# A change to a kernel

A Trainium2 kernel in raw Bass. Each change is traced through the code before it is run; then its result is given, and at the end why.

## The inputs

From the reference program:

~~~python
D_MODEL = 1024
BATCH = 1
SEQ = 256
DEPTH = 1
RNN_WIDTH = 1024
RNN_BLOCKS = 16
RNN_BLOCK_DIM = RNN_WIDTH // RNN_BLOCKS
CONV_WIDTH = 4
LRU_C = 8.0
N_HEADS = 8
HEAD_DIM = 128
ATTN_WIDTH = N_HEADS * HEAD_DIM
ROPE_DIM = HEAD_DIM // 4
ROPE_THETA = 500000.0
MOBA_BLOCK = 256
MOBA_TOPK = 3
Q_CHUNK = 256
N_EXPERTS = 32
TOP_K = 4
D_EXPERT = 1024
SWIGLU_LIMIT = 7.0
SWIGLU_ALPHA = 1.702
EXPERT_ROWS = 256
EPS = 1e-6
NEG = -1e30
kernel_name = 'hybrid_rglru_moba_moe'
_drawn_inputs = setup_inputs
def setup_inputs(seed: int = 0) -> dict:
    key = jax.random.key(seed)
    ks = jax.random.split(key, 21)
    f32 = jnp.float32
    def nrm(k, shape, scale):
        return jax.random.normal(k, shape, f32) * scale
    in_cols = 2 * RNN_WIDTH + 3 * ATTN_WIDTH + 2 * D_MODEL
    u = jax.random.uniform(ks[9], (DEPTH, RNN_WIDTH), f32, minval=0.9, maxval=0.999)
    s_lam = u ** (1.0 / LRU_C)
    return {
        'x': nrm(ks[0], (BATCH, SEQ, D_MODEL), 1.0),
        'norm_mix_g': 1.0 + nrm(ks[1], (DEPTH, D_MODEL), 0.02),
        'w_in': nrm(ks[2], (DEPTH, D_MODEL, in_cols), D_MODEL ** -0.5),
        'conv_w': nrm(ks[3], (DEPTH, CONV_WIDTH, RNN_WIDTH), CONV_WIDTH ** -0.5),
        'conv_b': nrm(ks[4], (DEPTH, RNN_WIDTH), 0.01),
        'lru_wx': nrm(ks[5], (DEPTH, RNN_BLOCKS, RNN_BLOCK_DIM, RNN_BLOCK_DIM), RNN_BLOCK_DIM ** -0.5),
        'lru_bx': nrm(ks[6], (DEPTH, RNN_WIDTH), 0.01),
        'lru_wa': nrm(ks[7], (DEPTH, RNN_BLOCKS, RNN_BLOCK_DIM, RNN_BLOCK_DIM), RNN_BLOCK_DIM ** -0.5),
        'lru_ba': nrm(ks[8], (DEPTH, RNN_WIDTH), 0.01),
        'lru_a_param': jnp.log(s_lam) - jnp.log1p(-s_lam),
        'w_proj_rnn': nrm(ks[10], (DEPTH, RNN_WIDTH, D_MODEL), RNN_WIDTH ** -0.5),
        'w_proj_attn': nrm(ks[11], (DEPTH, ATTN_WIDTH, D_MODEL), ATTN_WIDTH ** -0.5),
        'w_out': nrm(ks[12], (DEPTH, D_MODEL, D_MODEL), D_MODEL ** -0.5),
        'norm_ffn_g': 1.0 + nrm(ks[13], (DEPTH, D_MODEL), 0.02),
        'router_w': nrm(ks[14], (DEPTH, D_MODEL, N_EXPERTS), D_MODEL ** -0.5),
        'router_b': nrm(ks[15], (DEPTH, N_EXPERTS), 0.01),
        'expert_w_gu': nrm(ks[16], (DEPTH, N_EXPERTS, D_MODEL, 2 * D_EXPERT), D_MODEL ** -0.5),
        'expert_b_gu': nrm(ks[17], (DEPTH, N_EXPERTS, 2 * D_EXPERT), 0.01),
        'expert_w_down': nrm(ks[18], (DEPTH, N_EXPERTS, D_EXPERT, D_MODEL), D_EXPERT ** -0.5),
        'expert_b_down': nrm(ks[19], (DEPTH, N_EXPERTS, D_MODEL), 0.01),
        'norm_final_g': 1.0 + nrm(ks[20], (D_MODEL,), 0.02),
    }
def setup_inputs(seed=0):
    import zlib
    import numpy as np
    out = dict(_drawn_inputs(seed))
    spreads = {}
    factors = {'lru_bx': 21.683,
     'lru_ba': 34.255,
     'expert_b_gu': 8.0,
     'expert_b_down': 8.0,
     'norm_final_g': 8.727,
     'router_b': 2.706}
    for name, (base, spread) in spreads.items():
        noise = np.random.default_rng([zlib.crc32(name.encode()), seed]).standard_normal(out[name].shape)
        drawn = base * np.exp(spread * noise) if base else spread * noise
        out[name] = __import__('jax').numpy.asarray(drawn.astype(out[name].dtype))
    for name, factor in factors.items():
        out[name] = (out[name] * factor).astype(out[name].dtype)
    return out
~~~

## The kernel

This version passes the check below. Parts that the changes do not touch are left out, as marked.

~~~python
from contextlib import ExitStack
import numpy as np
import concourse.bass as bass
from concourse import mybir
D = 1024
T = 256
P = 128
KT = D // P
TT = T // P
H = 8
N_E = 32
TOP_K = 4
SLOTS = 64
PASSES = T // SLOTS
PER_PASS = N_E + 1
HALF = D // 2
EPS = 1e-6
NEG = -1e30
ROPE = 32
LRU_C = 8.0
WARM = 36
LIMIT = 7.0
ALPHA = 1.702
CONV = 4
LAND = 2
STEPS = 22
RING = 6
LAST_ROWS = ((0, 2), (2, 3), (3, 4))
N_BLK = 20
PIECES = 4
LOW, HIGH = -3.0e38, 3.0e38
# ... lines 32 to 37 stand in the diff
    ALU, ACT, AX = mybir.AluOpType, mybir.ActivationFunctionType, mybir.AxisListType
    ds = bass.ds
    SCALE = float(P) ** -0.5
    ctx = ExitStack()
    with ctx:
        def sb(name, shape, dt=f32):
            return ctx.enter_context(nc.sbuf_tensor(name, shape, dt))
        def sem(name):
            return ctx.enter_context(nc.semaphore(name))
        KB = 1024
        slab0 = -(-nc.sbuf_base // 32) * 32
        sb("slab", [P, 219 * KB // 4])
        def at(name, kb, shape, dt=f32):
            return nc.alloc_sbuf_tensor_at(name, shape, dt, offset=slab0 + int(kb * KB))
# ... lines 52 to 66 left out
        v_sb = at("v_sb", 184, [P, 4 * D])[:, :].rearrange("p (t c) -> p t c", t=TT)[:, :, 0:D]
        z_x, z_gate = at("z_x", 128, [P, KT, T]), at("z_gate", 136, [P, KT, T])
        z_gr, z_ga = at("z_gr", 144, [P, TT, D]), at("z_ga", 152, [P, TT, D])
        o_lo = at("o_lo", 128, [P, KT, T], f32r)
        xs = at("xs", 168, [P, TT, D])
        rot = [at("rot_q", 144, [ROPE, H, T]), at("rot_k", 152, [ROPE, H, T])]
        mix_hi, mix_lo = at("mix_hi", 168, [P, KT, T], f32r), at("mix_lo", 176, [P, KT, T], f32r)
        x1T, hn = at("x1T", 184, [P, KT, T]), at("hn", 168, [P, TT, D])
        wx_bd, wa_bd = at("wx_bd", 184, [P, KT, P]), at("wa_bd", 192, [P, KT, P])
        cos_t, sin_t = at("cos_t", 188, [ROPE, T]), at("sin_t", 189, [ROPE, T])
        causal = at("causal", 191, [P, P])
        sq_out = at("sq_out", 192, [P, TT, D], bf16)
# ... lines 79 to 86 stand in the diff
        xg = at("xg", 176, [P, 512])
        sel_g = [at(f"sel_g{i}", 178 + i, [P, TT, P]) for i in range(2)]
        sel = [at(f"sel{i}", 180 + i / 4, [P, TT, SLOTS], bf16) for i in range(2)]
        bsel = [at(f"bsel{i}", 199.3125 + i / 4, [P, SLOTS]) for i in range(2)]
        dn_last = [at(f"dn_last{h}", 16 * h, [P, DN_RUN, D]) for h in range(2)]
        actT_last, y_last = at("actT_last", 176, [P, 4, P]), at("y_last", 170, [P, 512])
        y_hold = at("y_hold", 168, [P, 4, HALF])
        squares = at("squares", 184, [P, TT, D], bf16)
        fin = at("fin", 188, [P, TT, D])
        part = [at(f"part{i}", 184 + 4 * i, [P, TT, D], bf16) for i in range(3)]
        b4 = at("b4", 196, [P, HALF])
        bdn4, gT4 = at("bdn4", 200, [P, HALF]), at("gT4", 202, [P, T])
        sel0 = at("sel0", 181, [P, TT, SLOTS])
# ... lines 100 to 109 left out
        ident = sb("ident", [P, P])
        tri = sb("tri", [P, P], bf16)
        ones = sb("ones", [P, P], bf16)
        iota = sb("iota", [P, SLOTS])
# ... lines 114 to 117 left out
        ss3, rstd3 = stat[:, 8:10], stat[:, 10:12]
        negm, gsum, rsum = stat[:, 12:14], stat[:, 14:16], stat[:, 16:18]
        mx = stat[:, 18:22].rearrange("p (b t) -> p b t", b=2)
        sm = stat[:, 22:26].rearrange("p (b t) -> p b t", b=2)
        cmax = stat[0:1, 26:27]
        spare = stat[:, 27:28]
        eps = stat[:, 28:29]
        cneg, cpos = stat[:, 32:40], stat[:, 40:48]
        spu = stat[:, 48:56]
        sp2 = stat[:, 56:64]
        ss2p = stat[:, 64:68].rearrange("p (t n) -> p t n", t=TT)
        cnt_i = sb("cnt_i", [1, 1], i32)
# ... lines 130 to 139 stand in the diff
        w_landed = [sem(f"w_landed{i}") for i in range(LAND)]
# ... lines 141 to 147 stand in the diff
        rot_landed = [sem("rotq_landed"), sem("rotk_landed")]
        consts_ready, bd_zeroed, pool_step = sem("consts_ready"), sem("bd_zeroed"), sem("pool_step")
        iota_ready, zrow_ready = sem("iota_ready"), sem("zrow_ready")
        bias_ready, dve_step = sem("bias_ready"), sem("dve_step")
        ss_ready, var_ready, sd_ready, xs_ready = (sem(n) for n in ("ss_ready", "var_ready", "sd_ready", "xs_ready"))
        xT_filled, xT_ready = sem("xT_filled"), sem("xT_ready")
        xT_hi = sem("xT_hi")
        ss1_ready, xs1_ready = sem("ss1_ready"), sem("xs1_ready")
        absap_ready, expap_ready, cc_ready = sem("absap_ready"), sem("expap_ready"), sem("cc_ready")
        xc_ready, rope_done = sem("xc_ready"), sem("rope_done")
        gates_filled, gates_read, tanh_done, a_ready = (sem(n) for n in (
            "gates_filled", "gates_read", "tanh_done", "a_ready"))
        zsig_ready, sxc_ready, a2_ready, m2_ready, mult_ready, gelu_ready, hg_ready, hghi_ready, hglo_ready = (
            sem(n) for n in ("zsig_ready", "sxc_ready", "a2_ready", "m2_ready", "mult_ready", "gelu_ready",
                             "hg_ready", "hghi_ready", "hglo_ready"))
        s_filled, negmax_ready, p_exp, p_ready = (sem(n) for n in (
            "s_filled", "negmax_ready", "p_exp", "p_ready"))
        pT_filled, pT_ready, o_filled, ohi_ready, o_ready = (sem(n) for n in (
            "pT_filled", "pT_ready", "o_filled", "ohi_ready", "o_ready"))
        mixr_done, mixsum_ready, mixT_filled, mixhi_ready, mix_ready = (sem(n) for n in (
            "mixr_done", "mixsum_ready", "mixT_filled", "mixhi_ready", "mix_ready"))
        first_half = sem("first_half")
        x1_ready, ss2_ready, var2_ready, sd2_ready, rstd2_ready, hn_ready = (sem(n) for n in (
            "x1_ready", "ss2_ready", "var2_ready", "sd2_ready", "rstd2_ready", "hn_ready"))
        x1T_filled, x1T_ready, x1T_last, rw_scaled, sel0_ready = (sem(n) for n in (
            "x1T_filled", "x1T_ready", "x1T_last", "rw_scaled", "sel0_ready"))
        part0_ready, rest_ready, part1_ready, parts_ready = (sem(n) for n in (
            "part0_ready", "rest_ready", "part1_ready", "parts_ready"))
        lg_filled, negm_ready, ex_ready, mask_ready, pos_filled, pos_ready = (sem(n) for n in (
            "lg_filled", "negm_ready", "ex_ready", "mask_ready", "pos_filled", "pos_ready"))
        gates_ready, count_ready, gT_filled, gT_ready, y_opened = (sem(n) for n in (
            "gates_ready", "count_ready", "gT_filled", "gT_ready", "y_opened"))
        sel_ready, gathered, xg_ready = sem("sel_ready"), sem("gathered"), sem("xg_ready")
        gu_used, dn_used, gu_read = sem("gu_used"), sem("dn_used"), sem("gu_read")
        wT_filled, wT_ready, glu_ready, sig_ready, t_ready, act_ready = (sem(n) for n in (
            "wT_filled", "wT_ready", "glu_ready", "sig_ready", "t_ready", "act_ready"))
        actT_filled, actT_ready, y_ready = sem("actT_filled"), sem("actT_ready"), sem("y_ready")
        added, held = sem("added"), sem("held")
        last_landed = [sem(f"last_landed{i}") for i in range(4)]
        moe_done, ss3_ready, sd3_ready, fin_ready = (sem(n) for n in (
            "moe_done", "ss3_ready", "sd3_ready", "fin_ready"))
        w_gu_rows = w_gu.rearrange("l e k n -> (l e k) n")
        w_dn_rows = w_down.rearrange("l e k n -> (l e k) n")
# ... lines 191 to 193 left out
        def overflow_passes(eng, most, body):
            with eng.If(most > SLOTS):
                with eng.Fori(1, PASSES, 1) as p:
# ... lines 197 to 211 left out
        def _(sp):
# ... lines 213 to 221 left out
                    early_landed[par][m], 16)
            def load_gu(row, par, wait):
                src = w_gu_rows[ds(row, D), :].rearrange("(p k) n -> p k n", p=P)
                for m in range(2):
                    wait(2 * m + 1)
                    sp.dma_start(gu[par][m][:, :, :], src[:, GU_RUN * m:GU_RUN * m + GU_RUN, :]).then_inc(
                        gu_landed[par][m], 16)
            def load_half(row, h, room):
                src = w_dn_rows[ds(row + h * HALF, HALF), :].rearrange("(p j) n -> p j n", p=P)
                sp.dma_start(dn[room][:, :, :], src).then_inc(dn_landed[room], 16)
            def load_dn(row, wait):
# ... lines 233 to 238 stand in the diff
            for u, src in enumerate(blocks):
                if u >= LAND:
                    sp.wait_ge(lo_ready, PIECES * (u - LAND + 1))
                src = src.rearrange("(k p) n -> p k n", p=P)
                if u == 0:
                    for i in range(2):
                        sp.dma_start(land[0][:, :, P * i:P * i + P], src[:, :, P * i:P * i + P]).then_inc(
                            first_landed[i], 16)
                    sp.dma_start(land[0][:, :, 256:512], src[:, :, 256:512]).then_inc(w_landed[0], 16)
                else:
                    sp.dma_start(land[u % LAND][:, :, :], src).then_inc(w_landed[u % LAND], 16)
                if u == 1:
                    for q in range(4):
                        sp.dma_start(b4[32 * q:32 * q + 32, :], b_gu[0, :, q * HALF:(q + 1) * HALF]).then_inc(
# ... lines 253 to 263 left out
                if u == 17:
                    sp.wait_ge(filled, 29)
                    for q in range(4):
                        sp.dma_start(bdn4[32 * q:32 * q + 32, :], b_down[0, :, (q % 2) * HALF:(q % 2 + 1) * HALF]
# ... lines 268 to 293 left out
            load_ring(3)
            load_ring(4)
            for m in range(4):
                sp.wait_ge(gu_used, 4 + m + 1)
                load_early(3, m)
            load_ring(5)
            load_ring(6)
            for e in range(4, RING):
                load_gu(e * D, e % 2, lambda m: sp.wait_ge(gu_used, 4 * e + (m + 1 - 8)))
                load_ring(2 * e - 1)
                load_ring(2 * e)
# ... lines 305 to 319 stand in the diff
            load_dn(E * D, lambda h: sp.wait_ge(dn_used, 2 * E + (h + 1 - 2)))
            most = most_rows(sp)
            src = [w_dn_rows[(N_E - 1) * D + h * HALF:(N_E - 1) * D + (h + 1) * HALF, :].rearrange(
                "(p j) n -> p j n", p=P) for h in range(2)]
            sp.wait_ge(gu_used, 4 * (N_E - 2) + 1)
            sp.dma_start(dn_last[0][:, :, :], src[0]).then_inc(last_landed[0], 16)
            sp.wait_ge(gu_used, 4 * (N_E - 2) + 2)
            for i, (a, b) in enumerate(LAST_ROWS):
                sp.dma_start(dn_last[1][:, a:b, :], src[1][:, a:b, :]).then_inc(last_landed[i + 1], 16)
            sp.wait_ge(dn_used, 2 * N_E)
            def again(p):
                with sp.Fori(0, N_E // 2, 1) as i:
                    E, row = p * N_E + 2 * i, i * (2 * D)
                    load_gu(row, 0, lambda m: sp.wait_ge(gu_used, 4 * E + (m + 1 - 8)))
                    load_dn(row, lambda h: sp.wait_ge(dn_used, 2 * E + (h + 1 - 2)))
                    load_gu(row + D, 1, lambda m: sp.wait_ge(gu_used, 4 * E + (m + 1 - 4)))
                    load_dn(row + D, lambda h: sp.wait_ge(dn_used, 2 * E + (h + 1)))
# ... lines 337 to 340 left out
            sp.dma_start(out[0, P:2 * P, HALF:D], fin[:, 1, HALF:D]).then_inc(out_landed, 16)
            sp.wait_ge(out_landed, 16 * 3)
        @block.gpsimd
        def _(pool):
# ... lines 345 to 349 left out
            link(pool.memset(ident[:, :], 0.0))
            pool.affine_select(out=ident[:, :], in_=ident[:, :], compare_op=ALU.not_equal, fill=1.0, base=0,
# ... lines 352 to 360 left out
            link(pool.iota(iota[:, :], pattern=[[1, SLOTS]], base=1, channel_multiplier=0,
# ... lines 362 to 374 left out
        def _(pe):
            mm = nc.tensor.matmul
            def keep_clock(bank, n):
                for _ in range(n):
                    mm(ps[:, bank, :], ones[:, :], ones[:, :].unsqueeze(1).to_broadcast([P, 4, P]),
                       start=True, stop=True)
            pe.wait_ge(consts_ready, 1)
            for _ in range(WARM):
                nc.tensor.transpose(ps[:, 0, 0:P], ident[:, :], ident[:, :])
            for t in range(TT):
                pe.wait_ge((xs_ready, xs1_ready)[t], 1)
                for k in range(KT):
                    last = nc.tensor.transpose(ps[:, 4 + k // 2, (k % 2) * T + t * P:(k % 2) * T + (t + 1) * P],
                                               xs[:, t, k * P:(k + 1) * P], ident[:, :])
                    if t == TT - 1 and k % 2 == 1:
                        last.then_inc(xT_filled, 1)
            def transposed(h, bank, src_hi, src_lo, base=0, first=False):
                for c in range(2):
                    b = (2 * h + c) % PIECES
                    to = ps[:, bank, c * T:(c + 1) * T]
                    pe.wait_ge(hi_ready, base + (2 * h + c + 1))
                    for k in range(KT):
                        if first and c == 0:
                            pe.wait_ge(xT_ready, k + 1)
                        mm(to, w_hi[:, b, k, :], src_hi[:, k, :], start=k == 0, stop=False)
                        mm(to, w_hi[:, b, k, :], src_lo[:, k, :], start=False, stop=False)
                    pe.wait_ge(lo_ready, base + (2 * h + c + 1))
                    for k in range(KT):
                        last = mm(to, w_lo[:, b, k, :], src_hi[:, k, :], start=False, stop=k == KT - 1)
                last.then_inc(filled, 1)
            def by_rows_of(h, bank, src_hi, src_lo, mixing=False, between=None):
                for c in range(2):
# ... lines 407 to 413 left out
                    def times_hi(t, src):
                        rows = slice(t * P, (t + 1) * P)
                        for k in ks:
                            mm(ps[:, bank + t, :], src[:, k, rows], w_hi_rows[:, p, k % 2, :],
                               start=k == 0 and src is src_hi, stop=False)
                    def times_lo(t):
                        rows = slice(t * P, (t + 1) * P)
                        for k in ks:
                            last = mm(ps[:, bank + t, :], src_hi[:, k, rows], w_lo_rows[:, p, k % 2, :],
# ... lines 423 to 452 left out
            def lru_gates(j):
# ... lines 454 to 460 left out
                mm(ps[:, b, 0:T], wx_bd[:, j, :], xc[:, j, :], start=True, stop=True)
                mm(ps[:, b, T:2 * T], wa_bd[:, j, :], xc[:, j, :], start=True, stop=True).then_inc(gates_filled, 1)
            for h in range(16):
                pe.wait_ge(evicted, h + 1)
                transposed(h, h % 4, x_hi, x_lo, first=h == 0)
# ... lines 466 to 468 left out
            def scores(i):
# ... lines 470 to 475 left out
                mm(ps[:, 4 + i % 2, 0:P], q[:, 0:P], k[:, 0:P], start=True, stop=True)
                mm(ps[:, 4 + i % 2, P:384], q[:, P:T], k, start=True, stop=True).then_inc(s_filled, 1)
            def transpose_p(i):
# ... lines 479 to 481 left out
                for c in range(3):
                    last = nc.tensor.transpose(ps[:, 6, c * P:(c + 1) * P], s_sb[i % 2][:, c * P:(c + 1) * P],
                                               ident[:, :])
                last.then_inc(pT_filled, 1)
            def times_v(i):
# ... lines 487 to 493 left out
                mm(o[:, 0:P], v0, pT[i % 2][:, 0:P], start=True, stop=True)
                mm(o[:, P:T], v0, pT[i % 2][:, P:T], start=True, stop=False)
                mm(o[:, P:T], v1, pT[i % 2][:, T:384], start=False, stop=True).then_inc(o_filled, 1)
# ... lines 497 to 520 left out
            def turn_mix(b):
                pe.wait_ge(mixr_done, 4)
                pe.wait_ge(mixsum_ready, 2 * b + 2)
                for j in (2 * b, 2 * b + 1):
                    for c in range(2):
                        for t in range(TT):
                            last = nc.tensor.transpose(ps[:, j, c * T + t * P:c * T + (t + 1) * P],
                                                       z_ga[:, t, (2 * j + c) * P:(2 * j + c + 1) * P], ident[:, :])
# ... lines 529 to 534 left out
            def transpose_x1(n):
                pe.wait_ge(x1_ready, 2)
                for c in range(2):
                    for t in range(TT):
                        last = nc.tensor.transpose(ps[:, n, c * T + t * P:c * T + (t + 1) * P],
                                                   x_sb[:, t, (2 * n + c) * P:(2 * n + c + 1) * P], ident[:, :])
                last.then_inc(x1T_filled, 1)
            def transpose_rest(t):
                pe.wait_ge(x1_ready, 2 + t + 1)
                for c in range(4):
                    last = nc.tensor.transpose(ps[:, 2 + t, c * P:(c + 1) * P],
                                               x_sb[:, t, (4 + c) * P:(5 + c) * P], ident[:, :])
                last.then_inc(x1T_filled, 1)
            def logits(t, ks):
                for k in ks:
                    last = mm(ps[:, t, 0:N_E], x1T[:, k, t * P:(t + 1) * P], rw[:, k, :],
# ... lines 551 to 568 left out
            def open_y(t):
                for h in range(2):
                    last = mm(ps[:, 2 * t + h, :], ident[:, :], x_sb[:, t, h * HALF:(h + 1) * HALF],
                              start=True, stop=False)
                last.then_inc(y_opened, 1)
            def add_bias(par):
                for c in range(2):
                    for h in range(2):
                        rows = slice(32 * (2 * c + h), 32 * (2 * c + h) + 32)
                        mm(ps[64 * h:64 * h + 64, 4 + c, :], bsel[par][rows, :], b4[rows, :], start=True, stop=False)
# ... lines 579 to 586 left out
            mm(ps[:, 7, 0:N_E], tri[:, :], maskb[:, 0, :], start=True, stop=True)
            mm(ps[:, 7, N_E:2 * N_E], ones[:, :], maskb[:, 0, :], start=True, stop=False)
            mm(ps[:, 7, N_E:2 * N_E], tri[:, :], maskb[:, 1, :], start=False, stop=True)
            mm(ps[:, 7, 64:96], ones[:, :], maskb[:, 0, :], start=True, stop=False)
            mm(ps[:, 7, 64:96], ones[:, :], maskb[:, 1, :], start=False, stop=True).then_inc(pos_filled, 1)
            keep_clock(6, 3)
            def gather(buf, bank=6):
                for k in range(KT):
                    for n, (t, q) in enumerate((t, q) for t in range(TT) for q in range(3)):
                        last = mm(ps[:, bank, k * SLOTS:(k + 1) * SLOTS], part[q][:, t, k * P:(k + 1) * P],
                                  sel[buf][:, t, :], start=n == 0, stop=n == 3 * TT - 1)
                last.then_inc(gathered, 1)
            def gather_first(q):
# ... lines 600 to 603 left out
                for j in range(2):
                    for t in range(TT):
                        last = mm(ps[:, 6 + q % 2, j * SLOTS:(j + 1) * SLOTS], hn[:, t, (2 * q + j) * P:(2 * q + j + 1) * P],
# ... lines 607 to 612 left out
            def add_b_down():
                pe.wait_ge(gates_ready, 1)
                for t in range(TT):
                    last = nc.tensor.transpose(ps[:, 7, t * P:(t + 1) * P], gates4[:, t], ident[:, :])
# ... lines 617 to 619 left out
                for q in range(4):
                    t, rows = q // 2, slice(32 * q, 32 * q + 32)
                    mm(ps[:, q, :], gT4[rows, t * P:(t + 1) * P], bdn4[rows, :], start=False, stop=False)
            def combine(par, t, y=y_sb, stop=False):
                for h in range(2):
                    last = mm(ps[:, 2 * t + h, :], wT[par][64 * h:64 * h + 64, t * P:(t + 1) * P],
                              y[64 * h:64 * h + 64, :], start=False, stop=stop)
                return last
            def up(E, X, par, first=False, early=0, over=False):
                if not first:
                    pe.wait_ge(xg_ready, X + (par + 1))
                    pe.wait_ge(gu_read, E + (par + 1))
                    add_bias(par)
                for m in range(4):
                    if early:
                        pe.wait_ge(early_landed[par][m], 16 * early)
                    elif m % 2 == 0:
                        pe.wait_ge(gu_landed[par][m // 2], 8 * E - 16 - 16 * (over and par))
                    if first and m < 3:
                        pe.wait_ge(xg_part, m + 1)
                    elif first:
                        pe.wait_ge(xg_ready, 1)
                    for r in range(2):
                        k = 2 * m + r
                        for c in range(2):
                            for h in range(2):
                                last = mm(ps[64 * h:64 * h + 64, 4 + c, :], xg[:, k * SLOTS:(k + 1) * SLOTS],
                                          gu[par][m // 2][:, m % 2 * 2 + r, c * D + h * HALF:c * D + (h + 1) * HALF],
                                          start=False, stop=k == KT - 1)
                    last.then_inc(gu_used, 1)
                    if first and m == 0:
                        gather_first(2)
                        gather_first(3)
            def turn_weights(X, par, bank=7):
                pe.wait_ge(parts_ready, TT)
                pe.wait_ge(sel_ready, X + (par + 1))
# ... lines 656 to 668 stand in the diff
                pe.wait_ge(dn_landed[j % 3], 16 * (j // 3 + 1))
                return dn[j % 3]
            def down(half, room, bank=6, src=actT, js=range(DN_RUN)):
                for j in js:
                    for h in range(2):
                        last = mm(ps[64 * h:64 * h + 64, bank, :], src[:, j, half * SLOTS:(half + 1) * SLOTS],
# ... lines 675 to 681 stand in the diff
                if not first:
                    pe.wait_ge(y_ready, E + par)
                gather(1 - par)
                pe.wait_ge(wT_ready, E + (par + 1))
                if meanwhile:
                    meanwhile()
                elif at_once:
# ... lines 689 to 721 stand in the diff
            def last_step():
                e = N_E - 1
                pe.wait_ge(wT_ready, e)
                up(e - 1, e - 1, 1, early=3)
                pe.wait_ge(actT_ready, e)
                down(0, wait_second(e - 1, 0)).then_inc(dn_used, 1)
                pe.wait_ge(gu_read, e + 2)
                turn_weights(e - 1, 1, 5)
                turn_act(e - 1, 1)
                down(1, wait_second(e - 1, 1)).then_inc(dn_used, 1)
                pe.wait_ge(actT_ready, e + 1)
                pe.wait_ge(last_landed[0], 16)
                down(0, dn_last[0], 4, actT_last).then_inc(dn_used, 1)
                pe.wait_ge(y_ready, e)
                combine(0, 0)
                for i, (a, b) in enumerate(LAST_ROWS):
                    pe.wait_ge(last_landed[i + 1], 16)
                    last = down(1, dn_last[1], 4, actT_last, range(a, b))
                last.then_inc(dn_used, 1)
# ... lines 741 to 745 left out
            expert(0, 0, 0, lambda: open_y(0), first=True, early=1, second=wait_ring)
            expert(0, 0, 1, add_b_down, early=1, second=wait_ring)
            most = most_rows(pe)
            for par in range(2):
                expert(2, 2, par, early=2, second=wait_ring)
            for par in range(2):
                expert(RING - 2, RING - 2, par, second=wait_ring)
            with pe.Fori(RING // 2, STEPS // 2, 1) as i:
                for par in range(2):
                    expert(2 * i, 2 * i, par)
            step(STEPS, 0, first=True)
            step(STEPS, 1)
# ... lines 758 to 764 stand in the diff
                for b in range(4):
                    mm(ps[:, b, :], ident[:, :], y_hold[:, b, :], start=True, stop=False)
                pe.wait_ge(sel_ready, PER_PASS * p)
# ... lines 768 to 774 stand in the diff
                last.then_inc(added, 1)
            overflow_passes(pe, most, again)
        @block.scalar
        def _(act):
            A = nc.scalar.activation
            act.dma_start(vec[:, :, :], vecs.rearrange("p (n k) -> p n k", n=N_VEC)).then_inc(vec_landed, 16)
            for _ in range(4):
                act.nop().then_inc(evicted, 1)
            act.wait_ge(spare_ready, 1)
            A(spare, spare, ACT.Sqrt)
            act.wait_ge(x_landed[0], 16)
# ... lines 786 to 836 left out
            def swap_rope(i, z):
                act.wait_ge(evicted, 4 + 12 + 4 * i)
                for half in range(2):
                    act.dma_start(rot[i][16 * half:16 * half + 16, :, :],
                                  z[16 * (1 - half):16 * (1 - half) + 16, :, :]).then_inc(rot_landed[i], 16)
# ... lines 842 to 928 left out
            for t in range(TT):
                act.wait_ge(x1_ready, t + 1)
                square(0, t, slice(0, 512))
# ... lines 932 to 934 left out
            square(1, 0, slice(512, 1024))
# ... lines 936 to 938 left out
            square(1, 1, slice(512, 1024))
# ... lines 940 to 953 left out
            def expert(E, par, meanwhile=None):
                act.wait_ge(wT_filled, E + (par + 1))
                A(wT[par][:, :], ps[:, 7, 0:T], ACT.Copy).then_inc(wT_ready, 1)
                act.wait_ge(glu_ready, E + (par + 1))
                A(act_s[:, :], g1[:, :], ACT.Sigmoid, scale=ALPHA).then_inc(sig_ready, 1)
                if meanwhile:
                    meanwhile()
                act.wait_ge(dn_used, 2 * E + 2 * (par + 1))
                A(y_sb[:, :], ps[:, 6, :], ACT.Copy).then_inc(y_ready, 1)
# ... lines 963 to 965 left out
            expert(0, 0)
            expert(0, 1, keep_gates)
# ... lines 968 to 971 left out
            with act.Fori(1, STEPS // 2, 1) as i:
                for par in range(2):
                    expert(2 * i, par)
            def step(E, par, first=False):
                act.wait_ge(glu_ready, E + (par + 1))
                A(act_s[:, :], g1[:, :], ACT.Sigmoid, scale=ALPHA).then_inc(sig_ready, 1)
                if not first:
                    act.wait_ge(dn_used, 2 * E + 2 * par)
                    A(y_sb[:, :], ps[:, 6, :], ACT.Copy).then_inc(y_ready, 1)
                act.wait_ge(wT_filled, E + (par + 1))
                A(wT[par][:, :], ps[:, 5, 0:T], ACT.Copy).then_inc(wT_ready, 1)
            step(STEPS, 0, first=True)
            step(STEPS, 1)
            with act.Fori(STEPS // 2 + 1, N_E // 2 - 1, 1) as i:
                for par in range(2):
                    step(2 * i, par)
            step(N_E - 2, 0)
            E = N_E - 2
            act.wait_ge(glu_ready, E + 2)
            A(act_s[:, :], g1[:, :], ACT.Sigmoid, scale=ALPHA).then_inc(sig_ready, 1)
            act.wait_ge(wT_filled, E + 2)
            A(wT[1][:, :], ps[:, 5, 0:T], ACT.Copy).then_inc(wT_ready, 1)
            act.wait_ge(dn_used, 2 * (E + 1))
            A(y_sb[:, :], ps[:, 6, :], ACT.Copy).then_inc(y_ready, 1)
            act.wait_ge(dn_used, 2 * (E + 2))
            A(y_last[:, :], ps[:, 4, :], ACT.Copy).then_inc(y_ready, 1)
            def again(p):
                with act.Fori(0, N_E // 2, 1) as i:
                    for par in range(2):
                        expert(p * N_E + 2 * i, par)
# ... lines 1002 to 1011 left out
            act.dma_start(out[0, P:2 * P, 0:HALF], fin[:, 1, 0:HALF]).then_inc(out_landed, 16)
        @block.vector
        def _(dve):
# ... lines 1015 to 1085 left out
            def gate_input(half):
                dve.wait_ge(gates_read, 4 * half + 4)
                js = slice(4 * half, 4 * half + 4)
                V.tensor_tensor(sx[:, js, :], sx[:, js, :], xc[:, js, :], ALU.mult).then_inc(sxc_ready, 1)
            def rotate(i, z, half):
                if half == 0:
                    dve.wait_ge(rot_landed[i], 32)
                heads = slice(4 * half, 4 * half + 4)
# ... lines 1094 to 1147 left out
            def mask_and_max(i):
# ... lines 1149 to 1155 left out
                V.reduce_max(mx[:, i % 2, 0:1], s[:, 0:P], AX.X)
                link(V.reduce_max(mx[:, i % 2, 1:2], s[:, P:384], AX.X))
# ... lines 1158 to 1185 left out
            def bank(b):
# ... lines 1187 to 1204 left out
            def leave_mix(j):
                dve.wait_ge(mixhi_ready, j + 1)
                V.tensor_tensor(mix_lo[:, 2 * j:2 * j + 2, :], bank(j), mix_hi[:, 2 * j:2 * j + 2, :].bitcast(f32),
# ... lines 1208 to 1223 left out
            for t in range(TT):
                half = x_sb[:, t, 0:512]
                V.tensor_tensor(half, half, ps[:, 4 + t, :], ALU.add).then_inc(x1_ready, 1)
            split_both(39)
            for t in range(TT):
# ... lines 1229 to 1232 left out
                half = x_sb[:, t, 512:1024]
                V.tensor_tensor(half, half, ps[:, 6 + t, :], ALU.add).then_inc(x1_ready, 1)
# ... lines 1235 to 1239 left out
            V.tensor_copy(bsel[0][:, :], ident4[:, 0:1].to_broadcast([P, SLOTS])).then_inc(bias_ready, 1)
# ... lines 1241 to 1243 left out
            link(V.reduce_sum(ss2, ss2p, AX.X))
# ... lines 1245 to 1272 left out
            link(V.reduce_max(cmax, ps[0:1, 7, 64:96], AX.X))
            V.tensor_copy(cnt_i[:, :], cmax).then_inc(count_ready, 1)
            def gate_weights():
                dve.wait_ge(ex_ready, TT)
                link(V.tensor_tensor(ex[:, :, :], ex[:, :, :], mask[:, :, :], ALU.mult))
                for t in range(TT):
                    ins = V.reduce_sum(gsum[:, t:t + 1], ex[:, t, :], AX.X)
# ... lines 1280 to 1286 left out
            def weigh(buf, e):
                for t in range(TT):
                    ins = V.tensor_scalar(sel_g[buf][:, t, :].rearrange("p (d s) -> p d s", d=2),
                                          iota[:, :].unsqueeze(1).to_broadcast([P, 2, SLOTS]),
                                          pos[:, t, ds(e, 1)], gates[:, t, ds(e, 1)], ALU.is_equal, ALU.mult)
                ins.then_inc(sel_ready, 1)
            def build(e, buf):
                V.tensor_copy(bsel[buf][:, :], ident4[:, ds(e, 1)].to_broadcast([P, SLOTS]))
                for t in range(TT):
                    V.tensor_scalar(sel[buf][:, t, :], iota[:, :], pos[:, t, ds(e, 1)], None, ALU.is_equal)
                weigh(buf, e)
            V.memset(stat[:, 30:31], 0.0).then_inc(gu_read, 1)
            def take_tokens(bank=6):
                V.tensor_tensor(xg[:, :].rearrange("p (k s) -> p k s", k=KT),
                                ps[:, bank, :].rearrange("p (k s) -> p k s", k=KT),
                                vec[:, V_GROW, :].unsqueeze(2).to_broadcast([P, KT, SLOTS]), ALU.mult).then_inc(
                    xg_ready, 1)
            def take_first(q):
# ... lines 1305 to 1308 left out
                V.tensor_tensor(xg[:, q * P:(q + 1) * P].rearrange("p (k s) -> p k s", k=2),
                                ps[:, 6 + q % 2, 0:P].rearrange("p (k s) -> p k s", k=2),
                                vec[:, V_GROW, 2 * q:2 * q + 2].unsqueeze(2).to_broadcast([P, 2, SLOTS]),
                                ALU.mult).then_inc(xg_ready if q == 3 else xg_part, 1)
            take_first(0)
            take_first(1)
            gate_weights()
            dve.wait_ge(gates_ready, 1)
            take_first(2)
            take_first(3)
            weigh(0, 0)
            for t in range(TT):
                dve.wait_ge(part0_ready, t + 1)
                V.tensor_tensor(hn[:, t, :], hn[:, t, :], part[0][:, t, :], ALU.subtract).then_inc(rest_ready, 1)
            for t in range(TT):
# ... lines 1324 to 1333 stand in the diff
                dve.wait_ge(t_ready, E + (par + 1))
                dve.wait_ge(sig_ready, E + (par + 1))
                V.tensor_tensor(act_s[:, :], l1[:, :], act_s[:, :], ALU.mult).then_inc(act_ready, 1)
# ... lines 1337 to 1357 stand in the diff
            keep_actT(E, 1, actT_last)
            def again(p):
                dve.wait_ge(moe_done, TT)
                V.tensor_copy(y_hold[:, :, :], ps[:, 0:4, :]).then_inc(held, 1)
                V.tensor_scalar(pos[:, :, :], pos[:, :, :], -float(SLOTS), None, ALU.add).then_inc(pos_ready, 1)
                dve.wait_ge(pos_ready, p + 1)
                build(0, 0)
                dve.wait_ge(gathered, PER_PASS * p)
                take_tokens()
                with dve.Fori(0, N_E // 2, 1) as i:
                    for par in range(2):
                        expert(p * N_E + 2 * i, p * PER_PASS + 2 * i - 1, 2 * i, par)
# ... lines 1370 to 1377 left out
            for h in range(2):
                V.scalar_tensor_tensor(out=fin[:, 1, h * HALF:(h + 1) * HALF], in0=ps[:, 2 + h, :],
                                       scalar=rstd3[:, 1:2], in1=gfin[:, h * HALF:(h + 1) * HALF],
                                       op0=ALU.mult, op1=ALU.mult).then_inc(fin_ready, 1)
def kernel(**inputs):
    import concourse.bacc as bacc
    from concourse.bass_utils import run_bass_kernel_spmd as run
    a = {k: np.ascontiguousarray(v) for k, v in inputs.items()}
    rows = [a["norm_mix_g"][0], *a["conv_w"][0], a["conv_b"][0], a["lru_bx"][0], a["lru_ba"][0], a["lru_a_param"][0],
            a["norm_ffn_g"][0], a["norm_ffn_g"][0].reshape(P, KT).T.reshape(D)]
    vecs = np.ascontiguousarray(np.stack(rows).reshape(N_VEC, KT, P).transpose(2, 0, 1).reshape(P, N_VEC * KT))
    half = ROPE // 2
    inv = (500000.0 ** (-np.arange(half, dtype=np.float32) * np.float32(2.0 / ROPE))).astype(np.float32)
# ... lines 1391 to 1407 left out
    return run(nc, [arrays], core_ids=[0]).results[0]["out_y"]
~~~

## The check

Each version is built for the chip and then run in the instruction-level simulator with its race detector on. The run must end, and the outputs must be finite and agree with the reference within bounds. A version can fail by a data race, a semaphore race, a deadlock, NaN or inf, wrong values, a read of memory that it has not written, or a refusal by the build. The simulator fills memory that was never written with NaN and refuses most reads of bytes that still belong to an earlier tile. The race detector takes semaphore waits and drains, with what follows from them, as order. Queue order serves between TensorE's matmuls and transposes, except in the row-tile case below; on another engine it does not order a compute instruction's write after an earlier compute instruction's read, whatever the distance. It also counts as data races, when nothing orders them, two engines on one PSUM bank and 32-partition quadrant, reads included; two matmuls from different row tiles of one tiling mode into one bank and quadrant; and two Pool instructions in which different Q7 cores both read or both write the same 16 partitions, the cores being counted from each operand's start partition. A wait on an engine's compute instruction covers its earlier compute instructions. Most reads of SBUF or PSUM bytes last written under another tensor's name are refused, padding included.

## Change 1, to the kernel above

~~~diff
--- before.py
+++ after.py
@@ -32,6 +32,7 @@
 V_GMIX, V_CONVW, V_CONVB, V_BX, V_BA, V_AP, V_GFFN, V_GROW, N_VEC = 0, 1, 5, 6, 7, 8, 9, 10, 11
 GU_RUN = 4
 DN_RUN = 4
+DN_WHOLE = 8
 def program(nc, x, vecs, rope, w_in, lru_wx, lru_wa, w_proj_rnn, w_proj_attn, w_out,
             router_w, router_b, w_gu, b_gu, w_down, b_down, norm_final_g, out):
     f32, f32r, bf16, i32 = mybir.dt.float32, mybir.dt.float32r, mybir.dt.bfloat16, mybir.dt.int32
@@ -79,8 +80,9 @@
         x_sb = at("x_sb", 160, [P, TT, D])
         gu = [[at(f"gu{par}_{m}", 96 * par + 32 * m, [P, GU_RUN, 2 * D]) for m in range(2)] for par in range(2)]
         dn = [at(f"dn{r}", kb, [P, DN_RUN, D]) for r, kb in enumerate((64, 80, 203))]
+        dn_whole = at("dn_whole", 64, [P, DN_WHOLE, D])
         gfin = at("gfin", 160, [P, D])
-        actT = at("actT", 164, [P, 4, P])
+        actT, actT_whole = at("actT", 164, [P, 4, P]), at("actT_whole", 164, [P, DN_WHOLE, SLOTS])
         y_sb = at("y_sb", 166, [P, 512])
         g1, l1, act_s = (at(n, 168 + 2 * i, [P, 512]) for i, n in enumerate(("g1", "l1", "act_s")))
         wT = [at(f"wT{i}", 174 + i, [P, T]) for i in range(2)]
@@ -130,10 +132,10 @@
         ps = ctx.enter_context(nc.psum_tensor("ps", [P, 8, 512], f32))
         hn_rows = hn[:, :, :].rearrange("q t (k p) -> q t k p", k=KT)
         x_rows = x_sb[:, :, :].rearrange("q t (p k) -> q t k p", k=KT)
-        def by_rows(t):
-            return t.rearrange("q (j p) -> q j p", j=DN_RUN)
-        def by_columns(t):
-            return t.rearrange("q (p j) -> q j p", j=DN_RUN)
+        def by_rows(t, run=DN_RUN):
+            return t.rearrange("q (j p) -> q j p", j=run)
+        def by_columns(t, run=DN_RUN):
+            return t.rearrange("q (p j) -> q j p", j=run)
         x_landed = [sem(f"x_landed{t}") for t in range(TT)]
         gathered_part, xg_part = sem("gathered_part"), sem("xg_part")
         first_landed, spare_ready = [sem(f"first_landed{i}") for i in range(2)], sem("spare_ready")
@@ -141,7 +143,7 @@
         hi_ready, lo_ready, filled, evicted = sem("hi_ready"), sem("lo_ready"), sem("filled"), sem("evicted")
         gu_landed = [[sem(f"gu_landed{p}_{m}") for m in range(2)] for p in range(2)]
         early_landed = [[sem(f"early_landed{p}_{m}") for m in range(4)] for p in range(2)]
-        dn_landed = [sem(f"dn_landed{r}") for r in range(3)]
+        dn_landed, whole_landed = [sem(f"dn_landed{r}") for r in range(3)], sem("whole_landed")
         (vec_landed, rope_landed, wx_landed, wa_landed, b4_landed, rw_landed, rbb_landed,
          bdn_landed, gfin_landed, out_landed) = (sem(n + "_landed") for n in (
              "vec", "rope", "wx", "wa", "b4", "rw", "rbb", "bdn", "gfin", "out"))
@@ -233,6 +235,10 @@
                 for h in range(2):
                     wait(h)
                     load_half(row, h, h)
+            def load_whole(row, used):
+                sp.wait_ge(dn_used, used)
+                sp.dma_start(dn_whole[:, :, :], w_dn_rows[ds(row, D), :].rearrange("(p j) n -> p j n", p=P)).then_inc(
+                    whole_landed, 16)
             def load_ring(j):
                 sp.wait_ge(dn_used, j - 2)
                 load_half(j // 2 * D, j % 2, j % 3)
@@ -305,15 +311,15 @@
             load_gu(RING * D, 0, lambda m: sp.wait_ge(gu_used, 4 * RING + (m + 1 - 8)))
             load_ring(2 * RING - 1)
             load_gu(RING * D + D, 1, lambda m: sp.wait_ge(gu_used, 4 * RING + (m + 1 - 4)))
-            load_dn(RING * D, lambda h: sp.wait_ge(dn_used, 2 * RING + (h + 1 - 2)))
+            load_whole(RING * D, 2 * RING)
             with sp.Fori(RING // 2 + 1, N_E // 2 - 1, 1) as i:
                 load_gu(i * (2 * D), 0, lambda m: sp.wait_ge(gu_used, 4 * (2 * i) + (m + 1 - 8)))
-                load_dn(i * (2 * D) - D, lambda h: sp.wait_ge(dn_used, 4 * i + (h + 1 - 4)))
+                load_whole(i * (2 * D) - D, 4 * i - 2)
                 load_gu(i * (2 * D) + D, 1, lambda m: sp.wait_ge(gu_used, 4 * (2 * i) + (m + 1 - 4)))
-                load_dn(i * (2 * D), lambda h: sp.wait_ge(dn_used, 4 * i + (h + 1 - 2)))
+                load_whole(i * (2 * D), 4 * i)
             E = N_E - 2
             load_gu(E * D, 0, lambda m: sp.wait_ge(gu_used, 4 * E + (m + 1 - 8)))
-            load_dn((E - 1) * D, lambda h: sp.wait_ge(dn_used, 2 * E + (h + 1 - 4)))
+            load_whole((E - 1) * D, 2 * E - 2)
             for m in range(4):
                 sp.wait_ge(gu_used, 4 * E + (m + 1 - 4))
                 load_early(E + 1, m)
@@ -656,13 +662,21 @@
                 for t in range(TT):
                     last = nc.tensor.transpose(ps[:, bank, t * P:(t + 1) * P], sel_g[par][:, t, :], ident[:, :])
                 last.then_inc(wT_filled, 1)
-            def turn_act(E, par):
+            def turn_act(E, par, whole=False):
                 pe.wait_ge(act_ready, E + (par + 1))
+                if whole:
+                    for j in range(DN_WHOLE):
+                        for h in range(2):
+                            rows = slice(64 * h, 64 * h + 64)
+                            last = mm(ps[rows, 7, j * SLOTS:(j + 1) * SLOTS], act_s[rows, j * SLOTS:(j + 1) * SLOTS],
+                                      ident[rows, rows], start=True, stop=True)
+                    last.then_inc(actT_filled, 1)
+                    return
                 for j in range(4):
                     last = nc.tensor.transpose(ps[:, 7, j * P:(j + 1) * P], act_s[:, j * P:(j + 1) * P], ident[:, :])
                 last.then_inc(actT_filled, 1)
             def wait_second(e, half):
-                pe.wait_ge(dn_landed[half], 16 * e + 16 * (5 - RING))
+                pe.wait_ge(dn_landed[half], 16 * e - 16 * (N_E - 2 - 5))
                 return dn[half]
             def wait_ring(e, half):
                 j = 2 * e + half
@@ -675,7 +689,15 @@
                                   room[:, j, h * HALF:(h + 1) * HALF],
                                   start=half == 0 and j == 0, stop=half == 1 and j == DN_RUN - 1)
                 return last
-            def expert(E, X, par, meanwhile=None, first=False, at_once=False, early=0, second=wait_second):
+            def down_whole(e, bank=6):
+                pe.wait_ge(whole_landed, 16 * e - 16 * (RING - 1))
+                for j in range(DN_WHOLE):
+                    for h in range(2):
+                        last = mm(ps[64 * h:64 * h + 64, bank, :], actT_whole[:, j, :],
+                                  dn_whole[:, j, h * HALF:(h + 1) * HALF], start=j == 0, stop=j == DN_WHOLE - 1)
+                    if j % DN_RUN == DN_RUN - 1:
+                        last.then_inc(dn_used, 1)
+            def expert(E, X, par, meanwhile=None, first=False, at_once=False, early=0, second=None):
                 up(E, X, par, first, early, at_once)
                 turn_weights(X, par)
                 pe.wait_ge(sel_ready, X + (par + 2))
@@ -689,33 +711,35 @@
                     keep_clock(7, 5)
                 if not (first or at_once):
                     combine(1 - par, 0)
-                turn_act(E, par)
+                turn_act(E, par, second is None)
                 if first or at_once:
                     keep_clock(4, 3)
                 else:
                     combine(1 - par, 1)
                 pe.wait_ge(actT_ready, E + (par + 1))
                 pe.wait_ge(xg_ready, X + (par + 2))
-                for half in range(2):
-                    room = second(E + (par - at_once), half)
-                    down(half, room).then_inc(dn_used, 1)
+                if second:
+                    for half in range(2):
+                        room = second(E + (par - at_once), half)
+                        down(half, room).then_inc(dn_used, 1)
+                else:
+                    down_whole(E + par)
                 if at_once:
                     pe.wait_ge(y_ready, E + (par + 1))
                     combine(par, 0)
                     combine(par, 1)
-            def step(E, par, first=False):
+            def step(E, par, first=False, whole=True):
                 pe.wait_ge(wT_ready, E + par)
                 up(E, E, par)
                 pe.wait_ge(actT_ready, E + par)
                 pe.wait_ge(sel_ready, E + (par + 2))
                 gather(1 - par, 7)
                 if not first:
-                    for half in range(2):
-                        down(half, wait_second(E + (par - 1), half)).then_inc(dn_used, 1)
+                    down_whole(E + (par - 1))
                 pe.wait_ge(gu_read, E + (par + 2))
                 turn_weights(E, par, 5)
                 pe.wait_ge(xg_ready, E + (par + 2))
-                turn_act(E, par)
+                turn_act(E, par, whole)
                 pe.wait_ge(y_ready, E + par)
                 combine(1 - par, 0)
                 combine(1 - par, 1)
@@ -758,7 +782,7 @@
             with pe.Fori(STEPS // 2 + 1, N_E // 2 - 1, 1) as i:
                 for par in range(2):
                     step(2 * i, par)
-            step(N_E - 2, 0)
+            step(N_E - 2, 0, whole=False)
             last_step()
             def again(p):
                 pe.wait_ge(held, p)
@@ -768,7 +792,7 @@
                 gather(0)
                 with pe.Fori(0, N_E // 2, 1) as i:
                     for par in range(2):
-                        expert(p * N_E + 2 * i, p * PER_PASS + 2 * i - 1, par, at_once=True)
+                        expert(p * N_E + 2 * i, p * PER_PASS + 2 * i - 1, par, at_once=True, second=wait_second)
                 for b in range(4):
                     last = mm(ps[:, b, :], zrow[0:1, :], ones[0:1, :].unsqueeze(1).to_broadcast([1, 4, P]),
                               start=False, stop=True)
@@ -1324,10 +1348,10 @@
                 dve.wait_ge(part1_ready, t + 1)
                 V.tensor_tensor(part[2][:, t, :], hn[:, t, :], part[1][:, t, :], ALU.subtract).then_inc(parts_ready, 1)
             dve.wait_ge(parts_ready, TT)
-            def activation(E, par):
+            def activation(E, par, run=DN_RUN):
                 dve.wait_ge(gu_used, 4 * E + 4 * (par + 1))
-                V.tensor_scalar(by_rows(g1[:, :]), by_columns(ps[:, 4, :]), LIMIT, None, ALU.min).then_inc(glu_ready, 1)
-                V.tensor_scalar(by_rows(l1[:, :]), by_columns(ps[:, 5, :]), LIMIT, -LIMIT, ALU.min, ALU.max).then_inc(gu_read, 1)
+                V.tensor_scalar(by_rows(g1[:, :], run), by_columns(ps[:, 4, :], run), LIMIT, None, ALU.min).then_inc(glu_ready, 1)
+                V.tensor_scalar(by_rows(l1[:, :], run), by_columns(ps[:, 5, :], run), LIMIT, -LIMIT, ALU.min, ALU.max).then_inc(gu_read, 1)
                 dve.wait_ge(gu_read, E + (par + 2))
                 V.scalar_tensor_tensor(out=l1[:, :], in0=l1[:, :], scalar=1.0, in1=g1[:, :], op0=ALU.add, op1=ALU.mult).then_inc(
                     t_ready, 1)
@@ -1337,21 +1361,24 @@
             def keep_actT(E, par, to=actT):
                 dve.wait_ge(actT_filled, E + (par + 1))
                 V.tensor_copy(to[:, :, :], ps[:, 7, :].rearrange("p (j s) -> p j s", j=4)).then_inc(actT_ready, 1)
-            def expert(E, X, e, par, bank=6):
+            def expert(E, X, e, par, bank=6, run=DN_RUN):
                 build(e + (par + 1), 1 - par)
-                activation(E, par)
+                activation(E, par, run)
                 dve.wait_ge(gathered, X + (par + 2))
                 take_tokens(bank)
                 keep_actT(E, par)
             for par in range(2):
                 expert(0, 0, 0, par)
             most = most_rows(dve)
-            with dve.Fori(1, STEPS // 2, 1) as i:
+            with dve.Fori(1, RING // 2, 1) as i:
                 for par in range(2):
                     expert(2 * i, 2 * i, 2 * i, par)
+            with dve.Fori(RING // 2, STEPS // 2, 1) as i:
+                for par in range(2):
+                    expert(2 * i, 2 * i, 2 * i, par, run=DN_WHOLE)
             with dve.Fori(STEPS // 2, N_E // 2 - 1, 1) as i:
                 for par in range(2):
-                    expert(2 * i, 2 * i, 2 * i, par, 7)
+                    expert(2 * i, 2 * i, 2 * i, par, 7, DN_WHOLE)
             E = N_E - 2
             expert(E, E, E, 0, 7)
             activation(E, 1)
~~~

### Trace

1. Inventory of the diff.
- Hunk 1 adds `DN_WHOLE = 8`.
- Hunk 2 adds `dn_whole` at 64 KB, [P, 8, 1024] fp32 (32 KB), and `actT_whole` at 164 KB, [P, 8, 64] fp32 (2 KB), beside `actT` at 164.
- Hunk 3 gives `by_rows` and `by_columns` a `run`.
- Hunk 4 adds the semaphore `whole_landed`.
- Hunks 5 and 6 add `load_whole` and use it for experts 6 to 29; expert 30 keeps `load_dn`.
- Hunk 7 adds a `whole` form of `turn_act` (PSUM bank 7, 64-row tiles) and changes the `wait_second` constant.
- Hunk 8 adds `down_whole`; hunk 9 selects it in the PE's `expert` and `step`.
- Hunks 10 and 11 mark expert 30 as not whole and pass `wait_second` in the overflow passes.
- Hunks 12 and 13 give the vector `activation` and `expert` a `run`, and split its loop at RING // 2.

2. Do the `whole_landed` counts match? `load_whole(RING * D, 12)` loads expert 6 and raises the semaphore to 16. The loop i = 4..14 loads 7 and 8, ..., 27 and 28; then `load_whole((E - 1) * D, 2 * E - 2)` loads 29. That is 24 loads. `down_whole(e)` waits `16 * e - 16 * (RING - 1)`: e = 6 gives 16, e = 7 gives 32, e = 29 gives 384 = 16 · 24. Each load waits until the previous whole buffer has been consumed, so two loads are never in flight on this semaphore. The counts close.

3. Can a whole load overwrite live bytes? `dn_whole` covers 64 to 96 KB, which is dn rooms 0 and 1. The last ring halves there are j = 9 (room 0) and j = 10 (room 1); j = 11 is in room 2 at 203 KB. `load_whole` for expert 6 waits dn_used >= 12, meaning all of experts 0 to 5. For expert 7 the wait is 4·4 − 2 = 14; `down_whole(6)` increments at j = 3 and j = 7, to 13 and 14. A middle trip, i = 11, waits 42 for expert 21 and 44 for expert 22. For expert 29 it waits 58, which expert 28 reaches. Then `load_dn(30 * D)` waits 59 for room 0 and 60 for room 1. Room 0 is bytes 64 to 80 KB, exactly j = 0..3 of `dn_whole`, and `down_whole(29)` signals 59 after j = 3. A wait on an engine's compute instruction covers its earlier compute instructions. This closes.

4. Is `wait_second` right? `dn_landed[0]` and `[1]` receive four ring loads each (j = 0, 3, 6, 9 and 1, 4, 7, 10), 64. Expert 30 raises each to 80. `16 * 30 - 16 * (N_E - 2 - 5)` is 480 − 400 = 80. In the first overflow pass, `second(E + (par - at_once), half)` gives e = 31, hence 96, the next load. This closes.

5. Is there a cycle on SP's queue? At i = 4 the order is gu 8, whole 7, gu 9, whole 8. Whole 7 needs dn_used 14, which needs expert 6's down, which needs whole 6 and gu 6, both issued before. In the delayed steps, whole 23 needs 46, produced by `down_whole(22)` in step 23 after `up(23)`; gu 23 was issued at i = 11. Step 24 needs gu 24, issued before whole 23. Expert 29 is multiplied in `step(30, 0)`, after `up(30)`, and gu 30 is issued ahead of whole 29. No cycle appears.

6. Do the new transposes put values where the down weights expect them? With run 8, `by_columns` and `by_rows` place column p·8 + j of a 512-half at j·64 + p. So `act_s[64h + s, 64j + p]` holds channel 512h + 8p + j of slot s. The matmul with `ident[rows, rows]` yields `ps[64h + p, 7, 64j + s]`. `"(p j) n -> p j n"` with j = 8 puts row 8(64h + p) + j on partition 64h + p. These agree. The copy in `keep_actT` moves 512 contiguous columns, so splitting them as 4 × 128 or 8 × 64 leaves the same byte positions.

7. Are these matmuls legal and free of collisions? lhsT is [64, 64], rhs is [64, 64], and both start at partition 0 or 64; the output starts at the same partition. The Trainium skill's PSUM page says quadrants of one bank are separate for collisions. The h = 0 tile writes quadrants 0 and 1, and h = 1 writes quadrants 2 and 3, so two row tiles do not share a bank and quadrant. Each has `start=True` with no later accumulation, so clearing bits between column groups loses nothing. Bank 7's earlier contents are released: in `expert`, `wT_ready` is awaited after `turn_weights`; in `step`, `xg_ready` for `E + (par + 2)` precedes `turn_act`. This closes.

8. Do the vector and PE modes switch at the same expert? DVE uses run 4 for experts 0 to 5, run 8 for 6 to 29 (`Fori(3, 11)` and `Fori(11, 15)`), and run 4 for 30 and 31. PE uses `second=wait_ring` through 5, whole for 6 to 29, then `whole=False` for 30, and `last_step` calls `turn_act` with its default. Step 30 still calls `down_whole(29)` before turning expert 30. The modes agree.

9. Who writes `actT_whole` before `down_whole` reads it? The reader is `mm(..., actT_whole[:, j, :], dn_whole[...])`. The name is new, so no unchanged omitted line can write it. Among the changed lines it appears only in its allocation and that read. The vector writer is `def keep_actT(E, par, to=actT)`, with `V.tensor_copy(to[:, :, :], ...)`. The new vector `expert` ends in `keep_actT(E, par)` with no `to`, even with `run=DN_WHOLE`. For expert 6 the 2 KB at 164 KB are therefore last written under the name `actT`, while the PE reads them as `actT_whole`. The check refuses most reads of bytes last written under another tensor's name. The waits are sound (`actT_ready` >= 7), so the copy has certainly happened and the owner is certainly `actT`.

10. Does `dn_whole` share this fault? `load_whole` writes through `dn_whole[:, :, :]`, and the read uses the same name. Expert 30 is loaded through `dn[h]` and read through `dn[half]`. Those are consistent; only the activation buffer has mismatched names.

11. Ranking: steps 2 to 8 leave no race, count or layout fault, and the numbers would be right on bytes alone. The fault in step 9 occurs on every schedule at expert 6's first `down_whole` matmul, before any output is written. The forecast is a refused read of bytes that still belong to another tensor.

Verdict before the run: it reads memory that it has not written, or goes out of bounds (chance of passing: 4 in 100).

### Result

The version read memory that it had not written, or went out of bounds.

~~~text
RuntimeError: Attempt to read data for sbuf tensor actT_whole_100 (id: 58) accessed memory that's potentially conflicting with
  - actT_99 (line 52, 
~~~

## Trying a fix

Step 9 found this fault. The refused tensor is `actT_whole_100`, and the conflicting tensor `actT_99` is the default target that `keep_actT(E, par)` keeps for experts 6 to 29. The message is cut after "line 52,". The repair must write run 8 under `actT_whole`.

~~~diff
--- before.py
+++ after.py
@@ -1359,7 +1359,7 @@
                 dve.wait_ge(sig_ready, E + (par + 1))
                 V.tensor_tensor(act_s[:, :], l1[:, :], act_s[:, :], ALU.mult).then_inc(act_ready, 1)
-            def keep_actT(E, par, to=actT):
+            def keep_actT(E, par, to=actT, run=DN_RUN):
                 dve.wait_ge(actT_filled, E + (par + 1))
-                V.tensor_copy(to[:, :, :], ps[:, 7, :].rearrange("p (j s) -> p j s", j=4)).then_inc(actT_ready, 1)
+                V.tensor_copy(to[:, :, :], ps[:, 7, :].rearrange("p (j s) -> p j s", j=run)).then_inc(actT_ready, 1)
             def expert(E, X, e, par, bank=6, run=DN_RUN):
                 build(e + (par + 1), 1 - par)
@@ -1367,5 +1367,5 @@
                 dve.wait_ge(gathered, X + (par + 2))
                 take_tokens(bank)
-                keep_actT(E, par)
+                keep_actT(E, par, actT_whole if run == DN_WHOLE else actT, run)
             for par in range(2):
                 expert(0, 0, 0, par)
~~~

Experts 6 to 29 are now copied as 8 by 64 into `actT_whole`, the name `down_whole` reads; all others keep `actT` or `actT_last`. Expert 30 writes `actT` only after its `actT_filled`, which follows `down_whole(29)` on the tensor queue. No count or byte range changes. The remaining risk is a fault first reached after expert 6, such as a collision between the 64-row tiles in bank 7, but their quadrants are disjoint. Chance of passing: 88 in 100.

The patched version passed the check.

The run confirms that one name for each copy and its read suffices, though both names still lie over the 2 KB; it was not run on a chip. The program does the same as before and only the check is quiet: bytes and order are unchanged and nothing is given up. "The repair must write" is too strong: writer and reader need only share a name. "First reached after expert 6" is false of the 64-row tiles: `turn_act` runs them before the refused read.

## Why change 1 failed

The deciding rule comes from the check: most reads of bytes last written under another tensor's name are refused. Before the change, `keep_actT` wrote these bytes and `down` read them through the one name `actT`, which protected them.

By the code, this read would not harm a chip: the address, layout and order were already right, so only the checker objects. No chip run is shown.

The trace in hindsight. The forecast was right. Step 9 decided it, by listing every printed use of `actT_whole`, finding no writer, and taking the owner from a default argument. Recounted: 1 + 11·2 + 1 = 24 whole loads, so expert 29 waits 16·24 = 384. `wait_second` gives 480 − 400 = 80, matching four ring loads and one for expert 30 on the semaphore of room 0 and on that of room 1. The wait before expert 21's load is 42.

The failing run stopped at this read, so it settles only step 9. The patched version keeps the load counts, the expert switch and the 64-row matmuls, so its pass supports steps 2, 3 and 5 to 8 in the simulator, and step 4 for expert 30. Whether the run entered the overflow passes is not shown, so step 4's remark on them rests on the arithmetic. The trace named no second fault, and none showed.

To carry over. When a change adds a second tensor name over an existing buffer, find for each read the instruction that last wrote those bytes, and check that it used the same name, looking also at the default arguments of unchanged helpers. Under this checker, for most reads, a matching address, layout and semaphore wait do not replace that match of names.
